# First expert group: order of the gated activations across the tensor, scalar and vector engines

A Trainium2 kernel in raw Bass, reviewed for correctness before it was run.

## The reference

~~~python
import jax, jax.numpy as jnp
from jax import lax
import numpy as np
D_MODEL = 2048
BATCH = 1
SEQ = 512
DEPTH = 1
D_PLE = 256
RMS_EPS = 1e-6
POOL_WINDOWS = (2, 4, 8, 16)
N_POOL_GROUPS = 4
POOL_GROUP_DIM = 128
D_POOL = N_POOL_GROUPS * POOL_GROUP_DIM
N_HEADS = 12
QK_NOPE_DIM = 128
QK_ROPE_DIM = 64
QK_HEAD_DIM = QK_NOPE_DIM + QK_ROPE_DIM
V_HEAD_DIM = 128
Q_LORA_RANK = 512
KV_LORA_RANK = 512
D_ATTN = N_HEADS * V_HEAD_DIM
ROPE_THETA = 10000.0
Q_BLOCK = 128
D_MIX = D_POOL + D_ATTN
D_IN = D_POOL + Q_LORA_RANK + KV_LORA_RANK + QK_ROPE_DIM
PEER_HEADS = 8
PEER_N_KEYS = 128
PEER_N_EXPERTS = PEER_N_KEYS * PEER_N_KEYS
PEER_TOPK = 16
PEER_HALF_DIM = 128
PEER_QUERY_DIM = 2 * PEER_HALF_DIM
PEER_TOKEN_CHUNK = 128
PEER_V_SCALE = 0.5
kernel_name = "hymba_pool_mla_peer_block"
def rmsnorm(x, g):
    xf = x.astype(jnp.float32)
    y = xf * lax.rsqrt(jnp.mean(xf * xf, axis=-1, keepdims=True) + RMS_EPS)
    return (y * g.astype(jnp.float32)).astype(x.dtype)
def rope_tables(positions):
    inv_freq = ROPE_THETA ** (-jnp.arange(0, QK_ROPE_DIM, 2, dtype=jnp.float32) / QK_ROPE_DIM)
    ang = positions.astype(jnp.float32)[..., None] * inv_freq
    return jnp.cos(ang), jnp.sin(ang)
def apply_rope(x, cos, sin):
    half = x.shape[-1] // 2
    x1, x2 = x[..., :half], x[..., half:]
    c = cos.astype(x.dtype)
    s = sin.astype(x.dtype)
    return jnp.concatenate([x1 * c - x2 * s, x2 * c + x1 * s], axis=-1)
def pool_mixer(xp, pool_w, pool_scale):
    b, s, _ = xp.shape
    xg = xp.astype(jnp.float32).reshape(b, s, N_POOL_GROUPS, POOL_GROUP_DIM)
    csum = jnp.cumsum(xg, axis=1)
    t = jnp.arange(s)
    outs = []
    for gi, w in enumerate(POOL_WINDOWS):
        c = csum[:, :, gi]
        lag = jnp.pad(c[:, :s - w], ((0, 0), (w, 0), (0, 0)))
        cnt = jnp.minimum(t + 1, w).astype(jnp.float32)[None, :, None]
        outs.append((c - lag) / cnt - xg[:, :, gi])
    pooled = jnp.stack(outs, axis=2).astype(xp.dtype)
    mixed = jnp.einsum('bsgc,gcd->bsgd', pooled, pool_w).reshape(b, s, D_POOL)
    return mixed * pool_scale
def mla_attention(q_c, kv_c, k_r, q_norm_g, w_uq, kv_norm_g, w_ukv, cos, sin):
    b, s, _ = q_c.shape
    q = (rmsnorm(q_c, q_norm_g) @ w_uq).reshape(b, s, N_HEADS, QK_HEAD_DIM)
    q_nope = q[..., :QK_NOPE_DIM]
    q_rope = apply_rope(q[..., QK_NOPE_DIM:], cos[:, :, None], sin[:, :, None])
    kv = (rmsnorm(kv_c, kv_norm_g) @ w_ukv).reshape(b, s, N_HEADS, QK_NOPE_DIM + V_HEAD_DIM)
    k_nope = kv[..., :QK_NOPE_DIM]
    v = kv[..., QK_NOPE_DIM:]
    k_rope = apply_rope(k_r, cos, sin)
    scale = QK_HEAD_DIM ** -0.5
    outs = []
    for qb in range(s // Q_BLOCK):
        q0 = qb * Q_BLOCK
        kend = q0 + Q_BLOCK
        sc = (jnp.einsum('bqhd,bkhd->bhqk', q_nope[:, q0:kend], k_nope[:, :kend])
              + jnp.einsum('bqhr,bkr->bhqk', q_rope[:, q0:kend], k_rope[:, :kend]))
        sc = sc.astype(jnp.float32) * scale
        causal = jnp.arange(kend)[None, :] <= (q0 + jnp.arange(Q_BLOCK))[:, None]
        sc = jnp.where(causal, sc, jnp.float32(-1e30))
        pr = jax.nn.softmax(sc, axis=-1).astype(v.dtype)
        outs.append(jnp.einsum('bhqk,bkhd->bqhd', pr, v[:, :kend]))
    o = jnp.concatenate(outs, axis=1)
    return o.reshape(b, s, D_ATTN)
def peer_ffn(xn, wq, sub_keys, u, v):
    b, s, d = xn.shape
    t = b * s
    xt = xn.reshape(t, d)
    q = (xt @ wq).reshape(t, PEER_HEADS, 2, PEER_HALF_DIM)
    sc = jnp.einsum('thpc,hpnc->thpn', q, sub_keys).astype(jnp.float32)
    top_v, top_i = lax.top_k(sc, PEER_TOPK)
    kk = PEER_TOPK * PEER_TOPK
    cand_v = (top_v[:, :, 0, :, None] + top_v[:, :, 1, None, :]).reshape(t, PEER_HEADS, kk)
    cand_id = (top_i[:, :, 0, :, None] * PEER_N_KEYS + top_i[:, :, 1, None, :]).reshape(t, PEER_HEADS, kk)
    best_v, best_pos = lax.top_k(cand_v, PEER_TOPK)
    expert = jnp.take_along_axis(cand_id, best_pos, axis=-1)
    gate = jax.nn.softmax(best_v, axis=-1).astype(xn.dtype)
    n_chunks = t // PEER_TOKEN_CHUNK
    def chunk_fn(args):
        xc, ec, gc = args
        hc = jnp.einsum('cd,chkd->chk', xc, u[ec])
        ac = gc * jax.nn.gelu(hc)
        return jnp.einsum('chk,chkd->cd', ac, v[ec])
    out = lax.map(chunk_fn, (
        xt.reshape(n_chunks, PEER_TOKEN_CHUNK, d),
        expert.reshape(n_chunks, PEER_TOKEN_CHUNK, PEER_HEADS, PEER_TOPK),
        gate.reshape(n_chunks, PEER_TOKEN_CHUNK, PEER_HEADS, PEER_TOPK)))
    return out.reshape(b, s, d)
def setup_inputs(seed: int = 0) -> dict:
    key = jax.random.key(seed)
    ks = jax.random.split(key, 24)
    f32 = jnp.float32
    nrm = lambda k, shape, sc: jax.random.normal(k, shape, f32) * sc
    gain = lambda k, shape: 1.0 + 0.02 * jax.random.normal(k, shape, f32)
    L = DEPTH
    return {
        "x": jax.random.normal(ks[0], (BATCH, SEQ, D_MODEL), f32),
        "p": jax.random.normal(ks[1], (DEPTH, BATCH, SEQ, D_PLE), f32),
        "positions": jnp.broadcast_to(jnp.arange(SEQ, dtype=jnp.int32), (BATCH, SEQ)),
        "mix_norm_g": gain(ks[2], (L, D_MODEL)),
        "w_in": nrm(ks[3], (L, D_MODEL, D_IN), D_MODEL ** -0.5),
        "pool_w": nrm(ks[4], (L, N_POOL_GROUPS, POOL_GROUP_DIM, POOL_GROUP_DIM), POOL_GROUP_DIM ** -0.5),
        "pool_scale": gain(ks[5], (L, D_POOL)),
        "q_norm_g": gain(ks[6], (L, Q_LORA_RANK)),
        "w_uq": nrm(ks[7], (L, Q_LORA_RANK, N_HEADS * QK_HEAD_DIM), Q_LORA_RANK ** -0.5),
        "kv_norm_g": gain(ks[8], (L, KV_LORA_RANK)),
        "w_ukv": nrm(ks[9], (L, KV_LORA_RANK, N_HEADS * (QK_NOPE_DIM + V_HEAD_DIM)), KV_LORA_RANK ** -0.5),
        "w_o": nrm(ks[10], (L, D_MIX, D_MODEL), D_MIX ** -0.5),
        "ffn_norm_g": gain(ks[11], (L, D_MODEL)),
        "peer_wq": nrm(ks[12], (L, D_MODEL, PEER_HEADS * PEER_QUERY_DIM), D_MODEL ** -0.5),
        "peer_sub_keys": nrm(ks[13], (L, PEER_HEADS, 2, PEER_N_KEYS, PEER_HALF_DIM), PEER_HALF_DIM ** -0.5),
        "peer_u": nrm(ks[14], (L, PEER_N_EXPERTS, D_MODEL), D_MODEL ** -0.5),
        "peer_v": nrm(ks[15], (L, PEER_N_EXPERTS, D_MODEL), PEER_V_SCALE),
        "ple_norm_g": gain(ks[16], (L, D_MODEL)),
        "ple_w_gate": nrm(ks[17], (L, D_MODEL, D_MODEL), D_MODEL ** -0.5),
        "ple_w_proj": nrm(ks[18], (L, D_PLE, D_MODEL), D_PLE ** -0.5),
        "final_norm_g": gain(ks[19], (D_MODEL,)),
    }
def reference(x, p, positions, mix_norm_g, w_in, pool_w, pool_scale, q_norm_g, w_uq,
              kv_norm_g, w_ukv, w_o, ffn_norm_g, peer_wq, peer_sub_keys, peer_u, peer_v,
              ple_norm_g, ple_w_gate, ple_w_proj, final_norm_g):
    cos, sin = rope_tables(positions)
    h = x
    o1 = D_POOL
    o2 = o1 + Q_LORA_RANK
    o3 = o2 + KV_LORA_RANK
    for i in range(DEPTH):
        z = rmsnorm(h, mix_norm_g[i]) @ w_in[i]
        y_pool = pool_mixer(z[..., :o1], pool_w[i], pool_scale[i])
        y_attn = mla_attention(z[..., o1:o2], z[..., o2:o3], z[..., o3:],
                               q_norm_g[i], w_uq[i], kv_norm_g[i], w_ukv[i], cos, sin)
        h = h + jnp.concatenate([y_pool, y_attn], axis=-1) @ w_o[i]
        h = h + peer_ffn(rmsnorm(h, ffn_norm_g[i]), peer_wq[i], peer_sub_keys[i], peer_u[i], peer_v[i])
        gate = jax.nn.sigmoid(rmsnorm(h, ple_norm_g[i]) @ ple_w_gate[i])
        h = h + gate * (p[i] @ ple_w_proj[i])
    return rmsnorm(h, final_norm_g)
_drawn_inputs = setup_inputs
def setup_inputs(seed=0):
    import zlib
    import numpy as np
    out = dict(_drawn_inputs(seed))
    spreads = {}
    factors = {'pool_scale': 18.488,
     'q_norm_g': 5.738,
     'kv_norm_g': 4.477,
     'ple_norm_g': 64.0,
     'final_norm_g': 8.472,
     'ffn_norm_g': 5.907}
    for name, (base, spread) in spreads.items():
        noise = np.random.default_rng([zlib.crc32(name.encode()), seed]).standard_normal(out[name].shape)
        drawn = base * np.exp(spread * noise) if base else spread * noise
        out[name] = __import__('jax').numpy.asarray(drawn.astype(out[name].dtype))
    for name, factor in factors.items():
        out[name] = (out[name] * factor).astype(out[name].dtype)
    return out
~~~

## The kernel before

This version passed the check below.

Parts that the change does not touch are left out, as marked.

~~~python
from contextlib import ExitStack
import concourse.bass as bass
import numpy as np
from concourse import mybir
F32 = mybir.dt.float32
F32R = mybir.dt.float32r
BF16 = mybir.dt.bfloat16
U32 = mybir.dt.uint32
I32 = mybir.dt.int32
ALU = mybir.AluOpType
ACT = mybir.ActivationFunctionType
AX = mybir.AxisListType
P = 128
T = 512
D = 2048
DC = D // P
TC = T // P
EPS = 1e-6
HEADS = 12
LC = 512 // P
QK = 192
SCALE = QK ** -0.5
WINDOWS = (2, 4, 8, 16)
PH = 8
TOPK = 16
NK = 128
HK = PH * TOPK
TD = 352
TCD = TD // P + 1
TK = 32
D_PLE = 256
U_IN = 0
N_IN = 13
U_HEAD0 = U_IN + N_IN
HEAD_HALF = 6
U_V = U_HEAD0 + 1
N_V = HEADS // 4
U_HEAD = U_V + N_V - 1
U_WO = U_HEAD + HEADS
U_WQ = U_WO + DC
GROUP = 4
N_GROUPS = NK // GROUP
U_ALONE = U_WQ + 2 * PH + 2 * (PH - 1)
ALONE = 12
U_BLOCK = U_ALONE + ALONE
PAIRS = 4
PLAIN = ALONE - PAIRS
GATE_UNITS = ALONE - PLAIN + 7
U_PEER = U_WQ + 2 * PH + N_GROUPS
PER_GROUP = 7
N_PEER = PER_GROUP * N_GROUPS
U_PROJ = U_PEER + N_PEER
U_AHEAD = U_PEER + 1 + PER_GROUP
N_AHEAD = U_PROJ - U_AHEAD
U_GATE = U_PROJ + 2
C_IDENT, C_IOTA, C_MASK, C_DUP = 0, 128, 256, 384
C_GAIN = 512
G_MIX, G_FFN, G_PLE, G_FIN, G_Q, G_KV, G_POOL = (C_GAIN + o for o in (0, 16, 32, 48, 64, 68, 72))
N_GAIN = 76
TB = 32
N_TB = TD // TB
PUT_TB = P // TB
ONE_TB = N_TB - PUT_TB
OH = 8
N_OH = ONE_TB * TB // OH
RUN = 4
ROWS = HK
EARLY = 8
ROWS_B = TK
ALL_ROWS = ROWS + ROWS_B
G_DOT = 15
def build_block(nc, x_t, p_t, positions, gains, consts, rope_cols, pool_inv, w_in, pool_w, w_head, w_v,
                w_o, w_q, keys, u_t, u_rows, v_t, v, w_proj, w_gate, out_t):
    ctx = ExitStack()
    with ctx:
        base = (nc.sbuf_base + 63) // 64 * 64
        h_dram = nc.dram_tensor("spilled_scores", (N_GROUPS, P, TD), F32, kind="Internal").ap()
        g_dram = nc.dram_tensor("gate_matrix", (N_TB, P, NK, TB), F32, kind="Internal").ap()
        def at(name, offset, shape, dtype=F32):
            return nc.alloc_sbuf_tensor_at(name, shape, dtype, offset=base + offset)
        K = 1024
# ... lines 82 to 179 left out
        H = TD * 4
# ... lines 181 to 184 left out
        h_s = at("h_s", one + 9 * H, [P, TD])
        g_tile = [x2[:, 0:N_TB, TD:TD + P].rearrange("p b (m t) -> p b m t", m=GROUP) for x2 in beside]
        h_pre = [x2[:, N_TB:N_TB + 4, TD:TD + TD // 4] for x2 in beside]
        h_g, h_a = (x2[:, 0:N_TB, TD + P:T] for x2 in beside)
# ... lines 189 to 195 left out
        row = [at(f"row{i}", one + o, [P, D])
               for i, o in enumerate((row_at_one, row_at_one + 8 * K, 40 * K - 256, 48 * K - 256))]
        pt = at("pt", one + 40 * K - 256, [P, 2, T])
        pt_hi = at("pt_hi", one + 44 * K - 256, [P, 2, T], F32R)
# ... lines 200 to 205 left out
        bank = [ctx.enter_context(nc.psum_tensor(f"bank{i}", [P, T], F32)) for i in range(8)]
        def sem(name):
            return ctx.enter_context(nc.semaphore(name))
# ... lines 209 to 281 left out
        g_in = [sem(f"g_in{i}") for i in range(2)]
        e_scaled, e_gelu, e_gated, e_hi, e_ready = (
            sem(f"e_{n}") for n in ("scaled", "gelu", "gated", "hi", "ready"))
        v_done = sem("v_done")
        v_added = sem("v_added")
# ... lines 287 to 303 left out
        PER_TOPK = 23
        ROPE_STEPS = 11
        ACC = DC + 1
        def a_slot(m, par):
            return m if m or not par else GROUP
        def head_block(j):
            return j if j < HEAD_HALF else j - HEAD_HALF + 8
# ... lines 311 to 339 left out
        assert first_a(N_GROUPS - 2) == ROWS and first_b(N_GROUPS - 2) == ROWS_B
        def peer_unit(g, k):
            return g * PER_GROUP + U_PEER + 1 + k
        def peer_slot(k, par):
# ... lines 344 to 350 left out
        U_SPARE = U_ALONE + 2
# ... lines 352 to 359 left out
        def spilled(n):
            return n * GROUP + GROUP - 1
        def quarters_before(q):
            return (q + 1) * 4 * GATE_UNITS // N_OH
# ... lines 364 to 369 left out
        def _(sp):
# ... lines 371 to 376 left out
            def load_peer(g, k, par, table, n, first=False):
                if first:
                    return load_unit(peer_unit(g, k), packed(table, n))
                x = ahead_buffer(k, par)
                sp.wait_ge(lo_ready, 2 * peer_unit(g, k) - 2)
                sp.dma_start(whole_two[x][:, :, :], table[n, :, :, :]).then_inc(raw_ahead[x], 16)
            def packed(w, n):
# ... lines 384 to 444 left out
            for b in range(stored, ONE_TB):
                store_block(b, b % 2)
            load_unit(U_PEER + 3, packed(u_t, GROUP))
            for s in range(2):
                sp.wait_ge(g_stored[s], 16 * (ONE_TB // 2))
# ... lines 450 to 452 left out
            def load_g(g, par):
                sp.dma_start(g_tile[par][:, :, :, :],
                             g_dram[:, :, bass.ds(g * GROUP, GROUP), :].rearrange("b j i t -> j b i t")
                             ).then_inc(g_in[par], 16)
                sp.dma_start(h_pre[par][:, :, :], by_quarters(h_dram[g])).then_inc(h_in[par], 16)
            def peer_group(g, par, first=False, last=False):
                if not first:
                    for m in range(1, GROUP - 1):
                        load_peer(g, m - 1, par, u_t, g * GROUP + m)
                if not first and not last:
                    sp.wait_ge(e_gated, GROUP * g)
                    load_g(g + 1, 1 - par)
                    load_peer(g, 2, par, u_t, (g + 1) * GROUP)
                for q in range(4):
                    load_peer(g, 3 + q - (1 if last else 0), par, v_t, g * 4 + q, first=first)
                    if first and q == 0:
                        load_g(g + 1, 1 - par)
# ... lines 470 to 475 left out
            peer_group(1, 1)
            with sp.Fori(1, N_GROUPS // 2 - 1) as g2:
                peer_group(2 * g2, 0)
                peer_group(2 * g2 + 1, 1)
            peer_group(N_GROUPS - 2, 0)
            sp.wait_ge(row_done, 2 * ALL_ROWS)
            sp.dma_start(pt[:, :, :], p_t).then_inc(p_in, 16)
            peer_group(N_GROUPS - 1, 1, last=True)
            for n in range(2):
                load_unit(U_PROJ + n, packed(w_proj, n))
# ... lines 486 to 493 left out
        def _(pe):
            def passes(out, blk, slot, m_hi, m_lo, first, last):
                pe.matmul(out, w_hi[slot][:, blk, :], m_hi, start=first, stop=False)
                pe.matmul(out, w_hi[slot][:, blk, :], m_lo, start=False, stop=False)
                return pe.matmul(out, w_lo[slot][:, blk, :], m_hi, start=False, stop=last)
            def half_in(u, s):
                pe.wait_ge(lo_ready, 2 * u + 1 + s)
# ... lines 501 to 743 left out
                                           start=part == 0, stop=part == 2)
                    mm.then_inc(g_done, 1)
            def gate_unit(i):
                def quarter_done(quarter):
                    for q in range(N_OH):
                        if quarters_before(q) == 4 * i + quarter + 1:
                            g_group(q, q % 2, first=q == 0)
                e = PLAIN + i
                if i < GATE_UNITS - 1:
                    spill(2 * (PH - 1) + e, e % 2, U_ALONE + e, (U_ALONE + e) % 2, quarter_done=quarter_done)
                else:
                    unit_dense(U_PEER, U_PEER % 2, 0, quarter_done=quarter_done)
            def turn_acc(i):
                if i >= 2:
                    pe.wait_ge(acc_added, i - 1)
                for j in range(4):
                    c = 4 * i + j
                    mm = pe.transpose(bank[6 + i % 2][:, j * P:(j + 1) * P], row_acc[:, c * P:(c + 1) * P], ident[:, :])
                mm.then_inc(acc_turned, 1)
            def fold_acc_b():
                pe.wait_ge(acc_added, 3)
                for c in range(DC):
                    mm = pe.matmul(bank[6][:, c * TK:(c + 1) * TK], row_acc_b[:, c * P:(c + 1) * P], fold[:, :],
                                   start=True, stop=True)
                mm.then_inc(acc_turned, 1)
            for i in range(GATE_UNITS):
                gate_unit(i)
            def first_product(u, slot, b, scaled):
                if scaled is not None:
                    pe.wait_ge(e_scaled, scaled)
                unit_dense(u, slot, b)
            def late_product(g, par, u, slot):
                half_in(u, 0)
                half_in(u, 1)
                for i, m in enumerate((0, 3, 1, 2)):
                    if i == 0:
                        pe.wait_ge(e_ready, GROUP * g + GROUP - 1)
                    elif i == 3:
                        pe.wait_ge(e_ready, GROUP * g + GROUP)
                    for c in range(4):
                        if i == 0:
                            pe.wait_ge(v_added, 16 * g - 3 + c)
                        a = a_slot(m, par)
                        mm = passes(bank[2 + c][:, 0:TD], 4 * m + c, slot, a_hi[a][:, :], a_lo[a][:, :], i == 0, i == 3)
                        if i == 3:
                            mm.then_inc(v_done if c < 3 else weights_used, 1)
            def second_product(g, par, q, u, slot, first=False):
                if q == 0:
                    pe.wait_ge(e_ready, GROUP * g + GROUP)
                half_in(u, 0)
                half_in(u, 1)
                for c in range(4):
                    if not (first and q == 0):
                        pe.wait_ge(v_added, 16 * g + 4 * q - 3 + c)
                    for m in range(GROUP):
                        a = a_slot(m, par)
                        mm = passes(bank[2 + c][:, 0:TD], 4 * m + c, slot, a_hi[a][:, :], a_lo[a][:, :],
                                    m == 0, m == GROUP - 1)
                    mm.then_inc(v_done if c < 3 else weights_used, 1)
            def peer_group(g, par, first=False, last=False, turn=False):
                for k, scaled in enumerate((g * GROUP, g * GROUP + 1, g * GROUP + 3)[:2 if last else 3]):
                    first_product(peer_unit(g, k), peer_slot(k, par), (1 + k + par) % 2,
                                  scaled=None if first and k == 0 else scaled)
                    if first and k != 1:
                        sparse_rows_b(k)
                        sparse_rows_b(k + 1)
                    if turn and k < 2:
                        if k == 0:
                            pe.wait_ge(row_done, 2 * ALL_ROWS)
                        turn_acc(2 * k)
                        turn_acc(2 * k + 1)
                    if turn and k == 2:
                        fold_acc_b()
                for q in range(4):
                    k = 3 + q - (1 if last else 0)
                    u, slot = peer_unit(g, k), place(peer_unit(g, k), peer_slot(k, par))
                    if last and q == 0:
                        late_product(g, par, u, slot)
                    else:
                        second_product(g, par, q, u, slot, first)
            peer_group(0, 0, first=True)
            peer_group(1, 1)
            with pe.Fori(1, N_GROUPS // 2 - 1) as g2:
                peer_group(2 * g2, 0)
                peer_group(2 * g2 + 1, 1)
            peer_group(N_GROUPS - 2, 0, turn=True)
            peer_group(N_GROUPS - 1, 1, last=True)
            pe.wait_ge(p_ready, 2)
            for n in range(DC):
                u, b = U_PROJ + n // 8, n % 8 * 2
                if n % 4 == 0:
                    half_in(u, n // 4 % 2)
                if n >= 8:
                    pe.wait_ge(dve_proj_out if n % 2 else act_proj_out, n // 2 - 3)
                elif 2 <= n < 6:
                    pe.wait_ge(v_added, 16 * N_GROUPS - 5 + n)
                for c in range(2):
                    mm = passes(bank[n % 8][:, :], b + c, u % 2, pt_hi[:, c, :], pt_lo[:, c, :], c == 0, c == 1)
                mm.then_inc(weights_used if n % 8 == 7 else proj_done, 1)
            pe.wait_ge(x3_ready, DC)
            pe.wait_ge(act_proj_out, DC // 4 + 1)
            pe.wait_ge(dve_proj_out, DC // 4 + 1)
            unit_x2(U_GATE, U_GATE % 2, 0)
            pe.wait_ge(dve_proj_out, DC // 2)
            pe.wait_ge(acc_step, 2 * ACC)
            pe.matmul(bank[7][:, :], ones[:, :], acc[:, :], start=True, stop=True).then_inc(stat_sum, 1)
            unit_x2(U_GATE + 1, (U_GATE + 1) % 2, 1)
            with pe.Fori(1, DC // 2 - 1) as i:
                for k in range(2):
                    pe.wait_ge(gate_pre, 2 * i + k - 1)
                    unit_x2(2 * i + k + U_GATE, (U_GATE + k) % 2, k)
            def column_sums(out, squares):
                for q in range(TC):
                    mm = pe.matmul(out[:, 2 * q:2 * q + 2], squares[:, q * P:(q + 1) * P], ones[:, 0:2],
                                   start=True, stop=True)
                mm.then_inc(stat_sum, 1)
            def sums_ahead(quarter):
                if quarter == 2:
                    pe.wait_ge(acc_step, 3 * ACC - 1)
                    column_sums(bank[6], acc)
            pe.wait_ge(gate_pre, DC - 3)
# ... lines 865 to 874 left out
        def _(act):
            def hi(u, slot, halves=(0, 1), n=8, ahead=0):
                slot = place(u, slot)
                for s in halves:
# ... lines 879 to 881 left out
                    act.activation(w_hi[slot][:, 8 * s:8 * s + n, :], raw[s][:, 0:n, :], ACT.Copy)\
                       .then_inc(hi_ready, 1)
            def hi_peer(g, k, par, halves=(0, 1), first=False):
                u, slot = peer_unit(g, k), peer_slot(k, par)
                if first:
                    return hi(u, slot, halves)
# ... lines 888 to 902 left out
            for i in range(4):
                if i < 2:
                    hi(0, 0, halves=(i,))
                for c in range(4 * i, 4 * i + 4):
                    if c == 0:
                        act.wait_ge(x_first, 16)
                    elif c == 1 or c % 4 == 0:
                        act.wait_ge(x_in[i], 16)
                    act.activation(x1_hi[:, c, :], h[:, c, :], ACT.Copy, scale=gain[:, c:c + 1])\
                       .then_inc(x1_hi_ready, 1)
            hi(1, 1)
# ... lines 914 to 945 left out
            def head_q(hd):
                act.wait_ge(q_done, hd + 1)
                act.activation(q_n[:, :], bank[0][:, :], ACT.Copy, scale=SCALE).then_inc(act_proj, 1)
            def head_k(u):
                act.wait_ge(weights_used, u + 1)
# ... lines 951 to 981 left out
            for g in range(4):
                act.wait_ge(pool_mixed, g + 1)
                act.activation(x1_hi[:, g, :], bank[2 + g][:, :], ACT.Copy,
                               scale=gain[:, G_POOL - C_GAIN + g:G_POOL - C_GAIN + g + 1]).then_inc(pool_hi, 1)
            hi(U_HEAD + 1, (U_HEAD + 1) % 2, n=HEAD_HALF)
            head_exp(0)
# ... lines 988 to 994 left out
            def residual_out(n, k):
# ... lines 996 to 998 left out
                act.activation(chunk(x2_hi, n), chunk(h, n), ACT.Copy,
                               scale=gain[:, bass.ds(n + G_FFN - C_GAIN, 1)])\
                   .then_inc(x2_hi_ready, 1)
                if not isinstance(n, int):
# ... lines 1003 to 1044 left out
            def rows_stage(n):
                if n >= 4:
                    act.wait_ge(stage_used, n - 3)
                for j in range(2):
                    c = 2 * n + j
                    ins = act.activation(stage[n % 4][:, j, :], h[:, c, T - P:T], ACT.Copy,
                                         scale=gain[:, c + G_FFN - C_GAIN:c + G_FFN - C_GAIN + 1])
                ins.then_inc(stage_ready, 1)
            def rows_evict(i):
# ... lines 1054 to 1099 left out
            def rows_stage_b(i):
                if i >= 2:
                    act.wait_ge(stage_b_used, i - 1)
                for j in range(4):
                    c = 4 * i + j
                    ins = act.activation(stage_b[i % 2][:, j, :].rearrange("p (q t) -> p q t", t=TK),
                                         h[:, c, TD:TD + TK].unsqueeze(1).to_broadcast([P, 4, TK]), ACT.Copy,
                                         scale=gain[:, c + G_FFN - C_GAIN:c + G_FFN - C_GAIN + 1])
                ins.then_inc(stage_b_ready, 1)
            def g_evict(b, s, q):
# ... lines 1110 to 1116 left out
                hi(U_ALONE + e, (U_ALONE + e) % 2, halves=(half,))
            def spill_alone(e):
                spill(2 * (PH - 1) + e, e % 2, U_ALONE + e)
            def g_free(b):
                if b >= 2:
                    act.wait_ge(g_stored[b % 2], 16 * (b // 2))
            def gate_set(q):
                b, e = divmod(q, TB // OH)
                for i in range(GATE_UNITS):
                    if begun(i) == q:
                        hi_half(PLAIN + i + 1, 0)
                if e == 0:
                    g_free(b)
                g_evict(b, b % 2, e)
                for i in range(GATE_UNITS):
                    if begun(i) == q:
                        hi_half(PLAIN + i + 1, 1)
                    if ended(i) == q and i < GATE_UNITS - 1:
                        spill_alone(PLAIN + i)
            act.wait_ge(expert_b_in, 16 * 8)
            rows_stage_b(0)
            for q in range(N_OH):
                gate_set(q)
            def rows_evict_b(i):
                act.wait_ge(stage_b_used, i + 1)
                if i == 0:
                    act.wait_ge(g_stored[0], 16 * ((ONE_TB + 1) // 2))
                    act.wait_ge(g_stored[1], 16 * (ONE_TB // 2))
                act.activation(x_rows_b[:, 4 * P * i:4 * P * (i + 1)], bank[6 + i % 2][:, :], ACT.Copy).then_inc(rows_out, 1)
            def gelu(j):
                act.wait_ge(e_scaled, j + 1)
                act.activation(h_g[:, :, :], by_blocks(h_s), ACT.Gelu_apprx_tanh).then_inc(e_gelu, 1)
            def gated_hi(j, a):
                act.wait_ge(e_gated, j + 1)
                act.activation(by_blocks(a_hi[a]), h_a[:, :, :], ACT.Copy).then_inc(e_hi, 1)
            def activate(j, a):
                gelu(j)
                gated_hi(j, a)
            def third_hi(c):
                act.wait_ge(v_added, 16 * (N_GROUPS - 1) + c + 1)
                act.wait_ge(acc_added, 5)
                act.activation(x2_hi[:, c, :], h[:, c, :], ACT.Copy,
                               scale=gain[:, G_PLE - C_GAIN + c:G_PLE - C_GAIN + c + 1]).then_inc(x3_hi_ready, 1)
                if c >= 2:
                    act.wait_ge(acc_step, ACC + c)
                act.activation(sq_h[c % 2][:, :], h[:, c, :], ACT.Square).then_inc(h3_sq, 1)
            def peer_group(g, par, first=False, last=False):
                p = g * GROUP + 1
                def between(k, j, a):
                    hi_peer(g, k, par, halves=(0,), first=first)
                    gelu(j)
                    hi_peer(g, k, par, halves=(1,), first=first)
                    gated_hi(j, a)
                if first:
                    act.wait_ge(row_done, EARLY)
                    hi_peer(g, 1, par, first=True)
                    act.wait_ge(g_stored[1], 16 * (ONE_TB // 2))
                    rows_stage_b(1)
                    act.wait_ge(g_done, 2 * (TB // OH) * ONE_TB)
                    gelu(0)
                    gated_hi(0, a_slot(0, par))
                    activate(p, a_slot(3, par))
                    hi_peer(g, 2, par, first=True)
                    activate(p + 1, a_slot(1, par))
                else:
                    between(1, p, a_slot(3, par))
                    between(2, p + 1, a_slot(1, par))
                if first:
                    rows_evict_b(0)
                    rows_evict_b(1)
                    rows_stage_b(2)
                    rows_stage_b(3)
                if last:
                    activate(p + 2, a_slot(2, par))
                else:
                    between(3, p + 2, a_slot(2, par))
                    between(4, p + 3, a_slot(0, 1 - par))
                    if first:
                        rows_evict_b(2)
                        rows_evict_b(3)
                for q in range(4):
                    if last and q == 3:
                        hi(U_PROJ, U_PROJ % 2, ahead=N_AHEAD)
                    elif last:
                        hi_peer(g, 3 + q, par)
                    elif q and not (first and q == 3):
                        hi_peer(g, 4 + q, par, first=first)
                    elif q:
                        hi_peer(1, 0, 1)
                    if last:
                        for c in range(4 * q, 4 * q + 4):
                            third_hi(c)
            peer_group(0, 0, first=True)
            peer_group(1, 1)
            with act.Fori(1, G_DOT // 2) as g2:
                peer_group(2 * g2, 0)
                peer_group(2 * g2 + 1, 1)
            peer_group(G_DOT - 1, 0)
            act.wait_ge(row_done, ALL_ROWS)
            act.activation(mix[:, :], dots[:, :], ACT.Gelu_apprx_tanh, scale=rinv_col[:, 0:1]).then_inc(dots_gelu, 1)
            act.activation(mix_b[:, :], dots_b[:, :], ACT.Gelu_apprx_tanh, scale=rinv_col[:, 2:3]).then_inc(dots_gelu, 1)
            peer_group(G_DOT, 1)
            with act.Fori(G_DOT // 2 + 1, N_GROUPS // 2 - 1) as g2:
                peer_group(2 * g2, 0)
                peer_group(2 * g2 + 1, 1)
            peer_group(N_GROUPS - 2, 0)
            act.wait_ge(p_in, 16)
            for c in range(2):
                act.activation(pt_hi[:, c, :], pt[:, c, :], ACT.Copy).then_inc(p_hi, 1)
            peer_group(N_GROUPS - 1, 1, last=True)
            hi(U_PROJ + 1, (U_PROJ + 1) % 2, ahead=N_AHEAD)
            for n in range(0, DC, 2):
                if n == 8:
                    hi(U_GATE, U_GATE % 2, ahead=N_AHEAD)
                act.wait_ge(proj_done, n + 1 - n // 8)
                act.activation(proj[:, n, :], bank[n % 8][:, :], ACT.Copy).then_inc(act_proj_out, 1)
            hi(U_GATE + 1, (U_GATE + 1) % 2, ahead=N_AHEAD)
            std(4, rinv)
            def gate_out(n, k, more=True):
                if more:
                    hi(n + U_GATE + 1, (U_GATE + 1 + k) % 2, ahead=N_AHEAD)
                act.wait_ge(gate_pre, n + 1)
                act.activation(g_sig[:, :], g_pre[:, :], ACT.Sigmoid).then_inc(gate_sig, 1)
                if not more:
# ... lines 1241 to 1255 left out
        def _(dve):
# ... lines 1257 to 1263 left out
            def lo_peer(g, k, par, halves=(0, 1), first=False):
                u, slot = peer_unit(g, k), peer_slot(k, par)
                if first:
                    return lo(u, slot, halves)
# ... lines 1268 to 1461 left out
            LOWEST = -3.0e38
# ... lines 1463 to 1541 left out
            query_out(1, 1, U_WQ + 1)
            def lo_half(u, slot, half):
                return lambda: lo(u, slot, halves=(half,))
            even, odd = U_WQ % 2, (U_WQ + 1) % 2
            lo(U_WQ + 3, odd)
            with dve.Fori(1, PH) as i:
                u = 4 * i + U_WQ - 2
                step, k = step_by_step(PER_TOPK * (i - 1))
                half_topk(step, 2 * i - 2, 0, late=lo_half(u + 2, even, 0))
                lo(u + 2, even, halves=(1,))
                query_out(2 * i, 0, u)
                half_topk(step, 2 * i - 1, 1)
                lo(u + 3, odd)
                best_pairs(step, mid=lo_half(u + 4, even, 0), late=lo_half(u + 4, even, 1))
                query_out(2 * i + 1, 1, u + 2)
                keys_and_gates(step, i - 1, between=lo_half(u + 5, odd, 0))
                lo(u + 5, odd, halves=(1,))
                assert k[0] == PER_TOPK
            step, k = step_by_step(PER_TOPK * (PH - 1))
            half_topk(step, 2 * PH - 2, 0, late=lo_half(U_ALONE + 2, even, 0))
            lo(U_ALONE + 2, even, halves=(1,))
            half_topk(step, 2 * PH - 1, 1)
            lo(U_ALONE + 3, odd)
            best_pairs(step, mid=lo_half(U_ALONE + 4, even, 0), late=lo_half(U_ALONE + 4, even, 1))
            keys_and_gates(step, PH - 1, between=lo_half(U_ALONE + 5, odd, 0))
            assert k[0] == PER_TOPK
            lo(U_ALONE + 5, odd, halves=(1,))
# ... lines 1569 to 1623 left out
            one_hots(1, 1)
            lo(U_ALONE + 8, U_ALONE % 2)
            row_dot(3, 1, row_loads(3))
            for q in range(N_OH):
                for i in range(GATE_UNITS):
                    for half in range(2):
                        if min(begun(i) + 1 + half, N_OH - 1) == q:
                            lo_half_of(PLAIN + i + 1, half)
                for k, at_set in ((4, 3), (5, 13), (6, N_OH - 2), (7, N_OH - 1)):
                    if at_set == q:
                        row_dot(k, k % 2, row_loads(k))
                if q + 2 < N_OH:
                    one_hots(q + 2, q % 2)
            def scale(j, m, par, n, u=None, b=None):
                if m == GROUP - 1:
                    dve.wait_ge(h_in[par], 16 * n + 16)
                    dve.tensor_tensor(by_quarters(h_s), h_pre[par][:, :, :], by_quarters(rinv), ALU.mult)\
                       .then_inc(e_scaled, 1)
                    return
                dve.wait_ge(weights_used, u + 1)
                dve.tensor_tensor(h_s[:, :], bank[b][:, 0:TD], rinv[:, 0:TD], ALU.mult).then_inc(e_scaled, 1)
            def gate(j, m, par, n):
                dve.wait_ge(e_gelu, j + 1)
                dve.wait_ge(g_in[par], 16 * n + 16)
                dve.tensor_tensor(h_a[:, :, :], h_g[:, :, :], g_tile[par][:, :, m, :], ALU.mult).then_inc(e_gated, 1)
            def gated_lo(j, m, par):
                a = a_slot(m, par)
                dve.wait_ge(e_hi, j + 1)
                dve.tensor_tensor(by_blocks(a_lo[a]), h_a[:, :, :], by_blocks(a_hi[a]).bitcast(F32), ALU.subtract)\
                   .then_inc(e_ready, 1)
            def add_acc(i):
                dve.wait_ge(acc_turned, i + 1)
                hc = h[:, 4 * i:4 * i + 4, T - P:T]
                dve.tensor_tensor(hc, bank[6 + i % 2][:, :].rearrange("p (c k) -> p c k", k=P), hc, ALU.add)\
                   .then_inc(acc_added, 1)
            def add_acc_b():
                dve.wait_ge(acc_turned, 5)
                hc = h[:, :, TD:TD + TK]
                dve.tensor_tensor(hc, bank[6][:, :].rearrange("p (c k) -> p c k", k=TK), hc, ALU.add).then_inc(acc_added, 1)
            def peer_group(g, g2, par, first=False, last=False, rows=lambda position: None, turn=False):
                p = g * GROUP + 1
                def lo_half(k, s):
                    if last and k == 6:
                        lo(U_PROJ, U_PROJ % 2, halves=(s,))
                    elif first and k == 7:
                        lo_peer(1, 0, 1, halves=(s,))
                    else:
                        lo_peer(g, k, par, halves=(s,), first=first)
                def chain(j, m, m_par, n, k, row, u=None, b=None):
                    scale(j, m, m_par, n, u, b)
                    rows(row)
                    lo_half(k, 0)
                    gate(j, m, m_par, n)
                    lo_half(k, 1)
                    gated_lo(j, m, m_par)
                if first:
                    lo_half(1, 0)
                    lo_half(1, 1)
                    dve.wait_ge(g_done, 2 * (TB // OH) * ONE_TB)
                    scale(0, 0, par, g2, U_PEER, 0)
                    rows(0)
                    gate(0, 0, par, g2)
                    gated_lo(0, 0, par)
                    scale(p, 3, par, g2)
                    gate(p, 3, par, g2)
                    gated_lo(p, 3, par)
                    scale(p + 1, 1, par, g2, peer_unit(g, 0), (1 + par) % 2)
                    lo_half(2, 0)
                    lo_half(2, 1)
                    rows(1)
                    gate(p + 1, 1, par, g2)
                    gated_lo(p + 1, 1, par)
                    rows(2)
                else:
                    chain(p, 3, par, g2, 1, 0)
                    rows(1)
                    chain(p + 1, 1, par, g2, 2, 2, peer_unit(g, 0), (1 + par) % 2)
                if turn:
                    add_acc(0)
                    add_acc(1)
                if last:
                    scale(p + 2, 2, par, g2, peer_unit(g, 1), (2 + par) % 2)
                    gate(p + 2, 2, par, g2)
                    gated_lo(p + 2, 2, par)
                else:
                    chain(p + 2, 2, par, g2, 3, 3, peer_unit(g, 1), (2 + par) % 2)
                    rows(4)
                if turn:
                    add_acc(2)
                    add_acc(3)
                def add_v(q, c):
                    if c < 3:
                        dve.wait_ge(v_done, 12 * g + 3 * q + c + 1)
                    else:
                        dve.wait_ge(weights_used, peer_unit(g, 3 + q - (1 if last else 0)) + 1)
                    hc = h[:, 4 * q + c, 0:TD]
                    dve.tensor_tensor(hc, bank[2 + c][:, 0:TD], hc, ALU.add).then_inc(v_added, 1)
                for q in range(4):
                    k = 4 + q - (1 if last else 0)
                    chained = q == 0 and not last
                    if chained:
                        scale(p + 3, 0, 1 - par, g2 + par, peer_unit(g, 2), (3 + par) % 2)
                        rows(5)
                    else:
                        rows((5, 6, 8, 10)[q])
                    lo_half(k, 0)
                    add_v(q, 0)
                    if chained:
                        gate(p + 3, 0, 1 - par, g2 + par)
                    lo_half(k, 1)
                    add_v(q, 1)
                    if chained:
                        if first:
                            dve.wait_ge(g_first, 16)
                            dve.wait_ge(g_stored[0], 16 * ((ONE_TB + 1) // 2))
                        gated_lo(p + 3, 0, 1 - par)
                    elif q == 2:
                        rows(9)
                    elif q == 1:
                        rows(7)
                    add_v(q, 2)
                    if turn and q == 0:
                        add_acc_b()
                    add_v(q, 3)
                    if last:
                        for c in range(2 * q, 2 * q + 2):
                            third_lo(c)
            def third_lo(c):
                dve.wait_ge(x3_hi_ready, c + 1)
                dve.scalar_tensor_tensor(x2_lo[:, c, :], h[:, c, :],
                                         gain[:, G_PLE - C_GAIN + c:G_PLE - C_GAIN + c + 1],
                                         x2_hi[:, c, :].bitcast(F32), ALU.mult, ALU.subtract).then_inc(x3_ready, 1)
            def in_group(g, op_a, op_b):
# ... lines 1757 to 1775 left out
            def mixes_of(g):
# ... lines 1777 to 1787 left out
                return in_group(g, mix_a, mix_b_)
            peer_group(0, 0, 0, first=True, rows=dots_of(0))
            for g in range(1, G_DOT):
                peer_group(g, g // 2, g % 2, rows=dots_of(g))
            for g in range(G_DOT, N_GROUPS - 2):
                peer_group(g, g // 2, g % 2, rows=mixes_of(g))
            peer_group(N_GROUPS - 2, N_GROUPS // 2 - 1, 0, turn=True)
            for c in range(2):
# ... lines 1796 to 1798 left out
            acc_clear()
            peer_group(N_GROUPS - 1, N_GROUPS // 2 - 1, 1, last=True)
            def proj_out(n):
                if n % 8 == 7:
# ... lines 1803 to 1853 left out
        def _(pool):
            pool.memset(zeros[:, :], 0.0).then_inc(zeros_made, 1)
            steps = [0]
            def win_do(ins):
                steps[0] += 1
                ins.then_inc(win_step, 1)
                pool.wait_ge(win_step, steps[0])
            for g, w in enumerate(WINDOWS):
                if g:
                    pool.wait_ge(pooled, g)
# ... lines 1864 to 1938 left out
            pool.wait_ge(expert_b_in, 16 * 8)
            pool.wait_ge(raw_loaded[1], 16 * (peer_unit(0, 3) + 1))
            for g in range(G_DOT):
                load_group(g, u_rows, start=0 if g else 2)
            for g in range(G_DOT, N_GROUPS - 2):
                load_group(g, v)
            for c in range(DC):
                pool.wait_ge(h3_sq, c + 1)
                pool.wait_ge(acc_step, ACC + c + 1)
                pool.tensor_tensor(acc[:, :], acc[:, :], sq_h[c % 2][:, :], ALU.add).then_inc(acc_step, 1)
def _units(w, rows, cols):
    return np.ascontiguousarray(w.reshape(rows, P, cols, P).transpose(2, 1, 0, 3))
def _columns(g):
    return np.asarray(g).reshape(-1, P).T
# ... lines 1953 to 1960 left out
def _rope_columns():
    freq = np.float32(10000.0) ** (-np.arange(0, 64, 2, dtype=np.float32) / np.float32(64))
    phase = np.repeat(np.array([np.pi / 2, np.pi / 2, np.pi, 0.0]), 32)
    return np.stack([np.tile(freq, 4), phase, np.arange(P) // TB * float(P * NK * TB) + np.arange(P) % TB], 1).astype(np.float32)
# ... lines 1965 to 1967 left out
def kernel(x, p, positions, mix_norm_g, w_in, pool_w, pool_scale, q_norm_g, w_uq, kv_norm_g, w_ukv, w_o,
# ... lines 1969 to 1978 left out
    arrays = {
# ... lines 1980 to 1995 left out
        "u_rows": a(peer_u)[0],
        "v_t": a(peer_v)[0].reshape(N_GROUPS, GROUP, P, 4, 4 * P).transpose(0, 3, 2, 1, 4).reshape(4 * N_GROUPS, P, 16, P),
        "v": a(peer_v)[0],
        "w_proj": a(ple_w_proj)[0].reshape(2, P, 2, 8, P).transpose(2, 1, 3, 0, 4).reshape(2, P, 16, P),
# ... lines 2000 to 2003 left out
    aps = {n: nc.dram_tensor(f"in_{n}", v.shape, mybir.dt.from_np(v.dtype), kind="ExternalInput").ap()
           for n, v in arrays.items()}
    out = nc.dram_tensor("out_t", (P, DC, T), F32, kind="ExternalOutput").ap()
# ... lines 2007 to 2010 left out
~~~

## The change

The start of group 0 is reordered so that the dense product of sub-block 1, already in PSUM, is scaled as soon as the first GELU has read `h_s`, instead of after sub-blocks 0 and 3 are finished. This frees bank 1 sooner, so the tensor engine can start the product for the next group's sub-block 0 on `e_scaled` 2 instead of 3. The conversion of that unit's weights moves forward on both the scalar and the vector engine. Sub-block 3, which comes from the spilled scores, takes the later turn, and the row-dot calls at positions 0 to 2 leave this opening stretch.

~~~diff
--- before.py
+++ after.py
@@ -800,9 +800,9 @@
                         mm = passes(bank[2 + c][:, 0:TD], 4 * m + c, slot, a_hi[a][:, :], a_lo[a][:, :],
                                     m == 0, m == GROUP - 1)
                     mm.then_inc(v_done if c < 3 else weights_used, 1)
             def peer_group(g, par, first=False, last=False, turn=False):
-                for k, scaled in enumerate((g * GROUP, g * GROUP + 1, g * GROUP + 3)[:2 if last else 3]):
+                for k, scaled in enumerate((g * GROUP, g * GROUP + 1, g * GROUP + (2 if first else 3))[:2 if last else 3]):
                     first_product(peer_unit(g, k), peer_slot(k, par), (1 + k + par) % 2,
                                   scaled=None if first and k == 0 else scaled)
                     if first and k != 1:
                         sparse_rows_b(k)
@@ -1173,12 +1173,12 @@
                     act.wait_ge(g_stored[1], 16 * (ONE_TB // 2))
                     rows_stage_b(1)
                     act.wait_ge(g_done, 2 * (TB // OH) * ONE_TB)
                     gelu(0)
+                    hi_peer(g, 2, par, first=True)
                     gated_hi(0, a_slot(0, par))
-                    activate(p, a_slot(3, par))
-                    hi_peer(g, 2, par, first=True)
-                    activate(p + 1, a_slot(1, par))
+                    activate(p, a_slot(1, par))
+                    activate(p + 1, a_slot(3, par))
                 else:
                     between(1, p, a_slot(3, par))
                     between(2, p + 1, a_slot(1, par))
                 if first:
@@ -1680,21 +1680,19 @@
                     lo_half(1, 0)
                     lo_half(1, 1)
                     dve.wait_ge(g_done, 2 * (TB // OH) * ONE_TB)
                     scale(0, 0, par, g2, U_PEER, 0)
-                    rows(0)
+                    dve.wait_ge(e_gelu, 1)
+                    scale(p, 1, par, g2, peer_unit(g, 0), (1 + par) % 2)
+                    lo_half(2, 0)
+                    lo_half(2, 1)
                     gate(0, 0, par, g2)
                     gated_lo(0, 0, par)
-                    scale(p, 3, par, g2)
-                    gate(p, 3, par, g2)
-                    gated_lo(p, 3, par)
-                    scale(p + 1, 1, par, g2, peer_unit(g, 0), (1 + par) % 2)
-                    lo_half(2, 0)
-                    lo_half(2, 1)
-                    rows(1)
-                    gate(p + 1, 1, par, g2)
-                    gated_lo(p + 1, 1, par)
-                    rows(2)
+                    gate(p, 1, par, g2)
+                    gated_lo(p, 1, par)
+                    scale(p + 1, 3, par, g2)
+                    gate(p + 1, 3, par, g2)
+                    gated_lo(p + 1, 3, par)
                 else:
                     chain(p, 3, par, g2, 1, 0)
                     rows(1)
                     chain(p + 1, 1, par, g2, 2, 2, peer_unit(g, 0), (1 + par) % 2)
~~~

## The check

The check is the build for the chip, then a run in the instruction-level simulator with its race detector on. The run must end, and the outputs must be finite and agree with the reference within bounds. The ways it can end:

A. it passes
B. a data race: two accesses to the same memory (SBUF, PSUM or DRAM) that nothing orders, a PSUM bank conflict among them
C. a semaphore race: a wait that different increments can meet, or an increment or clear that is not ordered with a wait and can change what the wait sees
D. deadlock or hang: instructions wait on each other for ever, whether the build finds the cycle, the simulator stops, or the run times out
E. NaN or inf turns up in an output or on the way
F. wrong values: finite, but they differ from the reference by more than the check allows
G. a read of memory that was never written or still holds another tile's data, or an access out of bounds
H. the build refuses the kernel: no space, an operand or instruction that the hardware rules do not allow, or a check of the builder such as low-precision accumulation
I. the chip stops the program with an error

## The review, before the run

**PSUM bank 1.** With `par=0`, k=0 (m=1) writes bank 1, k=1 (m=2) bank 0, and k=2 (next group's m=0) bank 1 again. The new DVE order increments `e_scaled` for m=0 (1), m=1 (2), m=3 (3). The new threshold `g * GROUP + 2` is therefore the increment of the instruction that reads bank 1. k=1 still waits for 1, the read of bank 0. Later groups keep 3. Safe.

**h_s.** `scale(0)` writes it and `gelu(0)` reads it. The added `dve.wait_ge(e_gelu, 1)` precedes the overwrite by `scale(p, 1, ...)`. The write for m=3 follows `gated_lo(p, 1)`, which waits `e_hi >= 2` and so follows `gelu(1)`. Safe.

**h_g.** `gelu(1)` follows `gated_hi(0)`, which waits `e_gated >= 1`, so `gate(0)` has read it. Safe.

**h_a.** Across engines, `gate(p, 1)` follows `gated_lo(0)`, whose wait `e_hi >= 1` shows that ACT has read `h_a`. On DVE itself, `gated_lo(0)` reads `h_a` and `gate(p, 1)` overwrites it next. Previously a `scale` stood between them, and its increment reached `gate` through `gelu`. Now `e_gelu >= 2` descends from a scale issued before `gated_lo(0)`. What remains is a write after a read on one in-order engine. The Trainium skill's VectorE page calls same-engine read-after-write unsafe without a semaphore; this is the opposite order. It is probably accepted, but it is a new dependence on queue order.

**Activation slots.** ACT uses `a_slot(1)` at p and `a_slot(3)` at p+1; DVE uses the same m at the same j. `second_product` waits `e_ready >= 4`, so the internal order does not matter. The slots share the `one` region, and both engines wait `g_done >= 2*4*7 = 56` before using them.

**Deadlock.**
- ACT runs gelu(0), hi(2), gated_hi(0), gelu(1), gated_hi(1), gelu(2), gated_hi(2).
- DVE runs scale 0, scale 1, lo(2), gate/lo 0, gate/lo 1, scale/gate/lo for m=3.
- `scale(p,1)` needs `weights_used` for `peer_unit(0,0)`. PE produces that without any result of this chain, since k=0 has `scaled=None`.
- hi(2) needs the load of `U_PEER + 3`, which SP issues before group 0 and which needs the raw halves freed by lo(1), earlier on DVE.
- `sparse_rows_b(0)` and `(1)` need stages that ACT makes before its `g_done` wait.

No cycle appears.

**Weight counters.** Units still pass hi and lo in the order 1, 2, 3, so the cumulative `hi_ready` and `lo_ready` thresholds hold. Finishing lo(2) earlier lets SP load `peer_unit(0, 3)` and Pool start its row gathers sooner. DVE's `g_done` wait still comes before lo(2), which covers the one-hot storage. Row buffers that alias something else cannot be settled from the shown lines.

**Input tiles.** `scale` for m=3 still waits `h_in`, and every gate waits `g_in`. The reload of parity 0 for group 2 waits `e_gated >= 4`, which still covers all four gates of group 0.

**Row dots: the place that deserves the least trust.** `rows(0)`, `rows(1)` and `rows(2)` are gone from the first branch. If any held a row, `row_done` would never reach `ALL_ROWS` and ACT would hang after group 14. `in_group` is not shown. The counts suggest those positions are empty:
- `EARLY` leaves 120 a-rows for 15 dot groups, 8 each if shared evenly.
- There are 11 positions per group, and b-rows can hardly be used in group 0, because `x_rows_b` is evicted during it.
- Eight rows fit positions 3 to 10 exactly.
- Pool skips two preloaded rows and waits for `peer_unit(0, 3)`, which suits a late start.

**Shapes and numerics.** The same operations run on the same operands; only their order changes. No accumulation changes.

Chances: A 64%, B 14%, C 2%, D 14%, E 1%, F 2%, G 2%, H 1%, I 0%.
Forecast: A.

## The result

The version failed with a data race.

~~~text
RaceCondition: Single-core race (core 0)
WRITE(beside1_165) without proper synchronization with prior op READ(beside1_165) which is DVE instruction #1388, but this WRITE is only synchronized with DVE instructions through #1387.
Prior Instruction I-10636 : DVE TensorTensor wait:S[e_hi]>=1 out=[dt.float32r@a_lo0_171_set:[[352, 128], [1, 352]]] in=[dt.float32@beside1_165_set+480:[[8192, 128], [512, 11], [1, 32]], dt.float32@a_hi0_166_set:[[352, 128], [1, 352]]] op=AluOpType.subtract  update:S[e_ready]++1
Current Instruction I-10639 : DVE TensorTensor wait:S[g_in0]>=16 out=[dt.float32@beside1_165_set+480:[[8192, 128], [512, 11], [1, 32]]] in=[dt.float32@beside0_164_set+480:[[8192, 128], [512, 11], [1, 32]], dt.float32@beside0_164_set+384:[[8192, 128], [512, 11], [1, 32]]] op=AluOpType.mult  update:S[e_gated]++1
~~~

## The repair

A later version passed the same check. Against the failing version:

~~~diff
--- before.py
+++ after.py
@@ -1681,18 +1681,19 @@
                     lo_half(1, 1)
                     dve.wait_ge(g_done, 2 * (TB // OH) * ONE_TB)
                     scale(0, 0, par, g2, U_PEER, 0)
                     dve.wait_ge(e_gelu, 1)
                     scale(p, 1, par, g2, peer_unit(g, 0), (1 + par) % 2)
                     lo_half(2, 0)
                     lo_half(2, 1)
                     gate(0, 0, par, g2)
                     gated_lo(0, 0, par)
+                    dve.wait_ge(e_ready, 1)
                     gate(p, 1, par, g2)
                     gated_lo(p, 1, par)
                     scale(p + 1, 3, par, g2)
                     gate(p + 1, 3, par, g2)
                     gated_lo(p + 1, 3, par)
                 else:
                     chain(p, 3, par, g2, 1, 0)
                     rows(1)
                     chain(p + 1, 1, par, g2, 2, 2, peer_unit(g, 0), (1 + par) % 2)
~~~

## Why

**The memory.** Both instructions in the message touch `h_a`. It is `x2[:, 0:N_TB, TD + P:T]` of the second buffer in `beside`, which is why the tool prints `beside1_165_set+480` (352 + 128).

The prior instruction subtracts `a_hi0` from it into `a_lo0`, waits `e_hi >= 1` and increments `e_ready`. That is `gated_lo(0, 0, par)`. The current one multiplies `beside0` at +480, which is `h_g`, by `beside0` at +384, which is `g_tile[0]` with m = 1 (352 + 32), and writes `h_a`. That is `gate(p, 1, par, g2)`.

**The lost order.** Before the change DVE issued `gated_lo(0)`, then `scale(p, 3)`, then `gate(p, 3)`. That gate waits `e_gelu >= 2`. `gelu(1)` waits `e_scaled >= 2`, which `scale(p, 3)` raises after `gated_lo(0)`. The chain scale, gelu, gate therefore proved that the earlier read had finished.

The change issues `scale(p, 1)` before `gate(0)` and `gated_lo(0)`, so `e_scaled` 2 says nothing about `gated_lo(0)`. The latest DVE instruction behind the waits of `gate(p, 1)` is `gate(0)`:
- `e_gelu` 2 comes from `gelu(1)`, which follows `gated_hi(0)` on ACT.
- `gated_hi(0)` waits `e_gated >= 1`, which `gate(0)` raises.

`gate(0)` stands directly before `gated_lo(0)` on DVE. This fits "only synchronized with DVE instructions through #1387" against a prior read at #1388. The wait `g_in0 >= 16` was already met at `gate(0)` and adds nothing. The overwrite of `h_a` thus has only queue order behind it, and the detector does not count that.

The next pair keeps its order: `scale(p + 1, 3)` stands between `gated_lo(p, 1)` and `gate(p + 1, 3)`. The other printed group paths also put a `scale` between a `gated_lo` and the next `gate`.

**The repair.** Its one added line, `dve.wait_ge(e_ready, 1)`, stands between `gated_lo(0, 0, par)` and `gate(p, 1, par, g2)`. `e_ready` is raised by `gated_lo` itself, and j = 0 is the first, so the value 1 means that this read of `h_a` is complete. DVE waits on an instruction already ahead of it in its own queue, so no cycle arises. This supplies a real completion order rather than hiding the pair from the check.

**What has nothing to do with it.** The repair leaves the rest of the change in place, and that version passed. The lower `e_scaled` threshold on the tensor engine, the earlier `hi_peer(g, 2, par, first=True)`, the swap of sub-blocks 1 and 3 and the removal of `rows(0)` to `rows(2)` are therefore not faults under this check. `dve.wait_ge(e_gelu, 1)` guards `h_s`, a different buffer.

**Not settled.** Whether other unordered pairs existed in the failing version could not show in its run, since the message names one pair; the repaired version passed with no further line. Moving `scale(p, 1, ...)` itself back between the two instructions should also restore the order, but would give up the early release of bank 1 (not run).

## On a chip

Nothing shown settles it: the Trainium skill's VectorE page reports stale same-engine reads after a write with no semaphore between, but gives no measurement of a write that follows a read. If the overwrite did reach `h_a` before `gated_lo(0)` had read it, the code shows that `a_lo0` would hold, in those elements, sub-block 1's values minus sub-block 0's high part, a finite wrong result.

## The review in hindsight

The review found the exact pair and its cause, then chose the other letter. It wrote that "`e_gelu >= 2` descends from a scale issued before `gated_lo(0)`" and went on: "What remains is a write after a read on one in-order engine." The step that went wrong is "It is probably accepted". That took queue order on DVE to count as synchronisation and gave B only 14%.

The printed code gave hints against this. `win_do` on the Pool engine waits on its own increment after every step, so the kernel does not trust in-order issue there, though its steps are not printed and may be reads after writes. In every other printed path a `scale` separates `gated_lo` from the next `gate`, and its increment travels through `gelu` back to the gate. The changed branch was the only printed place without that link, and `e_ready`, raised by the reader itself, was not waited on by DVE. "A new dependence on queue order" should have decided the forecast.

Its trust was lowest in the row dots. Those were sound: the repaired version passed without `rows(0)` to `rows(2)`.

## What to carry to other kernels

When instructions are moved earlier on an engine, look for buffers whose reuse was ordered only by the moved instruction's increment, travelling through another engine and back. For each overwrite and each engine that reads the buffer, trace the waits to the latest instruction they prove complete on that engine, and check that it is not before the last reader there, even when reader and writer share one engine. For a DMA reader, a wait on its own completion is the safe course: the Trainium skill's DMA page says that completion is not FIFO per issuing engine, so a later DMA's completion need not cover an earlier one's. Here the race detector did not accept queue order alone for a write after a read on the vector engine; a wait on the reader's own increment passed.
